# A change to a kernel

A Trainium2 kernel in Tile for eight cores. Each change is traced through the code before it is run; then its result is given, and at the end why.

## The inputs

From the reference program:

~~~python
D_MODEL = 1024
BATCH = 1
SEQ = 256
DEPTH = 1
HEAD_DIM = 64
MOBA_HEADS = D_MODEL // 128
MOBA_WIDTH = MOBA_HEADS * HEAD_DIM
DIFF_HEADS = D_MODEL // 256
DIFF_QK_WIDTH = DIFF_HEADS * 2 * HEAD_DIM
DIFF_VDIM = 2 * HEAD_DIM
DIFF_WIDTH = DIFF_HEADS * DIFF_VDIM
MIX_WIDTH = MOBA_WIDTH + DIFF_WIDTH
IN_WIDTH = 4 * MOBA_WIDTH + 2 * DIFF_QK_WIDTH + 2 * DIFF_WIDTH
MOBA_BLOCK = 256
MOBA_TOPK = 3
MOBA_QCHUNK = 32
DIFF_QBLOCK = 128
NORM_EPS = 1e-6
NEG_INF = -1e30
kernel_name = "hymba_moba_diffattn_alibi_block"
_drawn_inputs = setup_float32
def setup_float32(seed: int = 0) -> dict:
    key = jax.random.key(0)
    ks = jax.random.split(key, 13)
    f32 = jnp.float32
    nrm = lambda k, shape: jax.random.normal(k, shape, dtype=f32)
    return {
        "x": nrm(ks[0], (BATCH, SEQ, D_MODEL)),
        "norm_g": 1.0 + 0.02 * nrm(ks[1], (DEPTH, D_MODEL)),
        "w_in": nrm(ks[2], (DEPTH, D_MODEL, IN_WIDTH)) * D_MODEL ** -0.5,
        "moba_q_norm": 1.0 + 0.02 * nrm(ks[3], (DEPTH, HEAD_DIM)),
        "moba_k_norm": 1.0 + 0.02 * nrm(ks[4], (DEPTH, HEAD_DIM)),
        "diff_q_norm": 1.0 + 0.02 * nrm(ks[5], (DEPTH, HEAD_DIM)),
        "diff_k_norm": 1.0 + 0.02 * nrm(ks[6], (DEPTH, HEAD_DIM)),
        "lambda_q1": 0.1 * nrm(ks[7], (DEPTH, HEAD_DIM)),
        "lambda_k1": 0.1 * nrm(ks[8], (DEPTH, HEAD_DIM)),
        "lambda_q2": 0.1 * nrm(ks[9], (DEPTH, HEAD_DIM)),
        "lambda_k2": 0.1 * nrm(ks[10], (DEPTH, HEAD_DIM)),
        "diff_subln": 1.0 + 0.02 * nrm(ks[11], (DEPTH, DIFF_VDIM)),
        "w_out": nrm(ks[12], (DEPTH, MIX_WIDTH, D_MODEL)) * MIX_WIDTH ** -0.5,
    }
def setup_float32(seed=0):
    import zlib
    import numpy as np
    out = dict(_drawn_inputs(seed))
    spreads = {}
    factors = {'norm_g': 4.009,
     'moba_q_norm': 8.0,
     'moba_k_norm': 8.0,
     'diff_q_norm': 8.0,
     'diff_k_norm': 8.0,
     'lambda_q1': 25.992,
     'lambda_k1': 40.624,
     'lambda_q2': 21.78,
     'lambda_k2': 32.977,
     'diff_subln': 24.467}
    for name, (base, spread) in spreads.items():
        noise = np.random.default_rng([zlib.crc32(name.encode()), seed]).standard_normal(out[name].shape)
        drawn = base * np.exp(spread * noise) if base else spread * noise
        out[name] = __import__('jax').numpy.asarray(drawn.astype(out[name].dtype))
    for name, factor in factors.items():
        out[name] = (out[name] * factor).astype(out[name].dtype)
    return out
def setup_inputs():
    return {k: jnp.asarray(v).astype(jnp.bfloat16) for k, v in setup_float32(0).items()}
~~~

## The kernel

This version passes the check below.

~~~python
import numpy as np
import concourse.bass as bass
from concourse import mybir
BF = mybir.dt.bfloat16
F16 = mybir.dt.float16
F32 = mybir.dt.float32
ALU = mybir.AluOpType
ACT = mybir.ActivationFunctionType
AX = mybir.AxisListType
ET = mybir.EngineType
GROUPS = [list(range(8))]
EPS = 1e-6
LAMBDA_INIT = 0.2
NEG = -1e30
def input_shard_spec():
    return {
        "w_in": (None, None, "core_a"),
        "w_out": (None, None, ("core_a", "core_b", "hbm")),
    }
def _core_table():
    rows = np.zeros((8, 128, 8), np.float32)
    for i in range(8):
        f, j = divmod(i, 4)
        if f == 0:
            s0, s1 = 2.0 ** -(2 * j + 1), 2.0 ** -(2 * j + 2)
        else:
            s0 = s1 = 2.0 ** (-2.0 * (j + 1))
        rows[i, :, 0] = f
        rows[i, :, 1] = 1 - f
        rows[i, :, 2] = s0
        rows[i, :, 3] = s1
        rows[i, :, 4] = f / 128.0
        rows[i, :, 5] = f * EPS + (1 - f)
    return rows
def kernel(tc, ins, outs):
    nc = tc.nc
    table = nc.inline_tensor(_core_table(), name="core_table")
    with (
        tc.sbuf_pool(name="sb", bufs=1) as sb,
        tc.psum_pool(name="ps", bufs=1) as ps,
        tc.manual_schedule(engines={ET.PE, ET.Activation, ET.DVE, ET.SP, ET.Pool}),
    ):
        _body(tc, nc, ins, outs, table, sb, ps)
def _body(tc, nc, ins, outs, table, sb, ps):
    x, w_in, w_out, out = ins["x"], ins["w_in"], ins["w_out"], outs[0]
    V, S, P, T = nc.vector, nc.scalar, nc.gpsimd, nc.tensor
    x_sb = sb.tile([128, 2, 1024], BF, name="x_sb")
    for t in range(2):
        nc.sync.dma_start(out=x_sb[:, t, :], in_=x[0, t * 128:(t + 1) * 128, :])
    S.preload_act_table_set("natural_log_exp_and_others")
    g8 = sb.tile([128, 8], BF, name="g8")
    S.dma_start(out=g8[:], in_=ins["norm_g"][0].rearrange("(p c) -> p c", c=8))
    pid_a = S.partition_id()
    j_a = S.snap(pid_a % 4)
    pid_s = nc.sync.partition_id()
    j_s = nc.sync.snap(pid_s % 4)
    wv = w_in[0].rearrange("(p c) (s j e) -> p c s j e", c=8, s=4, j=4)
    w_sb = sb.tile([128, 4, 8, 128], BF, name="w_sb")
    def load_w(eng, j, s, c0, c1):
        eng.dma_start(out=w_sb[:, s, c0:c1, :], in_=wv[:, c0:c1, s, bass.ds(j, 1), :].rearrange("p c o e -> p c (o e)"))
    load_w(S, j_a, 1, 0, 8)
    load_w(nc.sync, j_s, 0, 0, 4)
    load_w(nc.sync, j_s, 0, 4, 8)
    load_w(nc.sync, j_s, 3, 0, 8)
    load_w(nc.sync, j_s, 2, 0, 8)
    wo = sb.tile([128, 8, 128], BF, name="wo")
    nc.sync.dma_start(out=wo[:], in_=w_out[0].rearrange("(r p) e -> p r e", p=128))
    zero = sb.tile([128, 128], BF, name="zero")
    V.memset(zero[:], 0.0)
    blk = sb.tile([128, 128], BF, name="blk")
    V.memset(blk[:], 0.0)
    V.memset(blk[0:64, 0:64], 1.0)
    V.memset(blk[64:128, 64:128], 1.0)
    ones = sb.tile([128, 128], BF, name="ones")
    V.memset(ones[:], 1.0)
    row1 = sb.tile([1, 128], F32, name="row1")
    V.memset(row1[:], 1.0)
    cb = sb.tile([128, 2], F32, name="cb")
    V.memset(cb[:, 0:1], EPS)
    V.memset(cb[:, 1:2], 64.0 * EPS)
    pid_v = V.partition_id()
    ident = sb.tile([128, 128], F16, name="ident")
    P.memset(ident[:], 1.0)
    P.affine_select(out=ident[:], in_=ident[:], pattern=[[-1, 128]], compare_op=ALU.is_equal, fill=0.0, base=0, channel_multiplier=1)
    rows = sb.tile([5, 128], BF, name="rows")
    for r, nm_ in enumerate(("moba_q_norm", "moba_k_norm", "diff_q_norm", "diff_k_norm")):
        P.dma_start(out=rows[r:r + 1, :].rearrange("o (h d) -> o h d", h=2), in_=ins[nm_][:, :].unsqueeze(1).to_broadcast([1, 2, 64]))
    P.dma_start(out=rows[4:5, :], in_=ins["diff_subln"][:, :])
    pid_p = P.partition_id()
    ct = sb.tile([128, 8], F32, name="ct")
    P.dma_start(out=ct[:], in_=table[bass.ds(pid_p, 1), :, :].rearrange("o p k -> (o p) k"))
    lamv = sb.tile([1, 4, 64], BF, name="lamv")
    for r, nm_ in enumerate(("lambda_q1", "lambda_k1", "lambda_q2", "lambda_k2")):
        P.dma_start(out=lamv[:, r, :], in_=ins[nm_][:, :])
    dist = sb.tile([128, 256], F32, name="dist")
    P.iota(dist[:], pattern=[[1, 256]], base=-128, channel_multiplier=-1, allow_small_or_imprecise_dtypes=True)
    bias = sb.tile([128, 2, 256], BF, name="bias")
    for c in range(2):
        P.tensor_scalar(out=bias[:, c, :], in0=dist[:], scalar1=ct[:, 2 + c:3 + c], scalar2=1.0, op0=ALU.mult, op1=ALU.mult)
        P.affine_select(out=bias[:, c, 128:256], in_=bias[:, c, 128:256], pattern=[[-1, 128]],
                        compare_op=ALU.is_ge, fill=NEG, base=0, channel_multiplier=1)
    warm_ps = ps.tile([128, 128], F32, name="warm_ps", tag="W")
    def warm(n):
        for _ in range(n):
            T.matmul(warm_ps[:], zero[:], zero[:], start=True, stop=True)
    warm(34)
    sp = sb.tile([128, 2, 2], F32, name="sp")
    junk = sb.tile([128, 2, 1024], BF, name="junk")
    rstd = sb.tile([128, 2], F32, name="rstd")
    xn = sb.tile([128, 2, 1024], F16, name="xn")
    xT = sb.tile([128, 8, 256], F16, name="xT")
    xT_ps = [ps.tile([128, 8, 128], F16, name=f"xT_ps{t}", tag=f"T{t}") for t in range(2)]
    g8f = sb.tile([128, 8], F32, name="g8f")
    for t in range(2):
        S.activation(junk[:, t, 0:512], x_sb[:, t, 0:512], ACT.Square, accum_out=sp[:, t, 0:1])
        V.scalar_tensor_tensor(out=junk[:, t, 512:1024], in0=x_sb[:, t, 512:1024], scalar=1.0 / 1024.0, in1=x_sb[:, t, 512:1024],
                               op0=ALU.mult, op1=ALU.mult, accum_out=sp[:, t, 1:2])
        V.tensor_scalar(out=sp[:, t, 1:2], in0=sp[:, t, 1:2], scalar1=EPS, scalar2=None, op0=ALU.add)
        S.activation(rstd[:, t:t + 1], sp[:, t, 0:1], ACT.Ln, scale=1.0 / 1024.0, bias=sp[:, t, 1:2])
        S.activation(rstd[:, t:t + 1], rstd[:, t:t + 1], ACT.Exp, scale=-0.5)
    V.tensor_copy(g8f[:], g8[:])
    for t in range(2):
        V.tensor_scalar(out=xn[:, t, :], in0=x_sb[:, t, :], scalar1=rstd[:, t:t + 1], scalar2=None, op0=ALU.mult)
    for t in range(2):
        xnv = xn[:, t, :].rearrange("p (d c) -> p c d", c=8)
        sl = slice(t * 128, (t + 1) * 128)
        for c in (0, 1, 2, 5, 6, 3, 4, 7):
            T.transpose(xT_ps[t][:, c, :], xnv[:, c, :], ident[:])
        for a, b in ((0, 3), (3, 5)):
            V.tensor_tensor(out=xT[:, a:b, sl], in0=xT_ps[t][:, a:b, :], in1=g8f[:, a:b].unsqueeze(2).to_broadcast([128, b - a, 128]), op=ALU.mult)
        for c in (5, 6, 7):
            S.activation(xT[:, c, sl], xT_ps[t][:, c, :], ACT.Copy, scale=g8f[:, c:c + 1])
    ORDER = (0, 1, 2, 5, 6, 3, 4, 7)
    small_ps = ps.tile([128, 8], F32, name="small_ps", tag="V")
    T.matmul(small_ps[:, 0:5], rows[:, :], ident[0:5, 0:5], start=True, stop=True)
    cols = sb.tile([128, 5], F32, name="cols")
    V.tensor_copy(cols[:], small_ps[:, 0:5])
    gains = sb.tile([128, 4], F32, name="gains")
    gqk = sb.tile([128, 1], F32, name="gqk")
    hgain = sb.tile([128, 1], F32, name="hgain")
    V.tensor_tensor(out=gains[:, 0:1], in0=cols[:, 0:1], in1=cols[:, 1:2], op=ALU.mult)
    V.tensor_tensor(out=gains[:, 1:2], in0=cols[:, 2:3], in1=cols[:, 3:4], op=ALU.mult)
    V.tensor_tensor(out=gains[:, 0:1], in0=gains[:, 0:1], in1=ct[:, 1:2], op=ALU.mult)
    V.scalar_tensor_tensor(out=gqk[:], in0=gains[:, 1:2], scalar=ct[:, 0:1], in1=gains[:, 0:1], op0=ALU.mult, op1=ALU.add)
    V.tensor_scalar(out=gains[:, 2:3], in0=cols[:, 4:5], scalar1=ct[:, 0:1], scalar2=(1.0 - LAMBDA_INIT), op0=ALU.mult, op1=ALU.mult)
    V.tensor_tensor(out=hgain[:], in0=gains[:, 2:3], in1=ct[:, 1:2], op=ALU.add)
    ss_ps = [ps.tile([128, 256], F32, name=f"ss_ps{i}", tag=("SS", "T0")[i]) for i in range(2)]
    sq = sb.tile([128, 2, 256], BF, name="sq")
    rs = sb.tile([128, 2, 256], F32, name="rs")
    kT = sb.tile([128, 256], F16, name="kT")
    qT = sb.tile([128, 256], F16, name="qT")
    k_ps = ps.tile([128, 256], F32, name="k_ps", tag="K")
    q_ps = ps.tile([128, 256], F32, name="q_ps", tag="Q")
    g_ps = ps.tile([128, 256], F32, name="g_ps", tag="G")
    def proj(pt, s, cs):
        for c in cs:
            T.matmul(pt[:], w_sb[:, s, c, :], xT[:, c, :], start=(c == cs[0] and pt_first[s]), stop=(c == cs[-1] and pt_last[s]))
    pt_first, pt_last = {1: True, 0: True, 3: True}, {1: True, 0: False, 3: False}
    proj(k_ps, 1, ORDER)
    S.activation(sq[:, 0, :], k_ps[:], ACT.Square)
    proj(q_ps, 0, (0, 1, 2, 3))
    T.matmul(ss_ps[0][:], blk[:], sq[:, 0, :], start=True, stop=True)
    S.activation(rs[:, 0, :], ss_ps[0][:], ACT.Ln, scale=1.0 / 64.0, bias=cb[:, 0:1])
    S.activation(rs[:, 0, :], rs[:, 0, :], ACT.Exp, scale=-0.5)
    V.scalar_tensor_tensor(out=kT[:], in0=k_ps[:], scalar=gqk[:, 0:1], in1=rs[:, 0, :], op0=ALU.mult, op1=ALU.mult)
    pt_first[0], pt_last[0] = False, True
    proj(q_ps, 0, (4, 5, 6, 7))
    S.activation(sq[:, 1, :], q_ps[:], ACT.Square)
    proj(g_ps, 3, (0, 1, 2, 3))
    T.matmul(ss_ps[1][:], blk[:], sq[:, 1, :], start=True, stop=True)
    S.activation(rs[:, 1, :], ss_ps[1][:], ACT.Ln, scale=1.0, bias=cb[:, 1:2])
    S.activation(rs[:, 1, :], rs[:, 1, :], ACT.Exp, scale=-0.5)
    V.tensor_tensor(out=qT[:], in0=q_ps[:], in1=rs[:, 1, :], op=ALU.mult)
    s_ps, p_sb = {}, {}
    for t in (0, 1):
        kn = 128 * (t + 1)
        p_sb[t] = sb.tile([128, 2, 256], F16, name=f"p_sb{t}")
        for c in range(2):
            s_ps[t, c] = ps.tile([128, 256], F32, name=f"s{t}{c}", tag=("T1", "SS", "T0", "K")[2 * t + c])
    def score_bias(t, c):
        kn = 128 * (t + 1)
        T.matmul(s_ps[t, c][:, 0:kn], ident[:], bias[:, c, 256 - kn:256], start=True, stop=False)
    def score(t, c):
        kn = 128 * (t + 1)
        T.matmul(s_ps[t, c][:, 0:kn], qT[c * 64:(c + 1) * 64, t * 128:(t + 1) * 128], kT[c * 64:(c + 1) * 64, 0:kn], start=False, stop=True)
    score_bias(0, 0)
    score_bias(0, 1)
    pt_first[3], pt_last[3] = False, True
    proj(g_ps, 3, (4, 5, 6, 7))
    ga = sb.tile([128, 256], F32, name="ga")
    gs = sb.tile([128, 256], F32, name="gs")
    S.activation(ga[:], g_ps[:], ACT.Abs)
    S.activation(ga[:], ga[:], ACT.Exp, scale=-1.0)
    S.activation(ga[:], ga[:], ACT.Ln, bias=1.0)
    score_bias(1, 0)
    score_bias(1, 1)
    for t, c in ((0, 0), (0, 1), (1, 0), (1, 1)):
        score(t, c)
    lj = sb.tile([1, 2, 64], F32, name="lj")
    ld = sb.tile([1, 2], F32, name="ld")
    le = sb.tile([1, 2], F32, name="le")
    nl1 = sb.tile([1, 1], F32, name="nl1")
    lv = lamv[:].rearrange("p (h o) d -> p h o d", o=2)
    P.tensor_tensor(out=lj[:], in0=lv[:, :, 0, :], in1=lv[:, :, 1, :], op=ALU.mult)
    V.reduce_sum(ld[:], lj[:], axis=AX.X)
    S.activation(le[:], ld[:], ACT.Exp)
    P.tensor_scalar(out=nl1[:], in0=le[:, 1:2], scalar1=le[:, 0:1], scalar2=-LAMBDA_INIT, op0=ALU.subtract, op1=ALU.add)
    T.matmul(small_ps[:, 5:6], row1[:], nl1[:], start=True, stop=True)
    v_ps = ps.tile([128, 2, 128], F32, name="v_ps", tag="W")
    vs = sb.tile([128, 2, 2, 128], BF, name="vs")
    for t in range(2):
        for c in range(8):
            T.matmul(v_ps[:, t, :], xT[:, c, t * 128:(t + 1) * 128], w_sb[:, 2, c, :], start=(c == 0), stop=(c == 7))
    nm = sb.tile([128, 2, 2], F32, name="nm")
    rsum = sb.tile([128, 2, 2], F32, name="rsum")
    for t in (0, 1):
        kn = 128 * (t + 1)
        for c in range(2):
            V.tensor_reduce(out=nm[:, t, c:c + 1], in_=s_ps[t, c][:, 0:kn], axis=AX.X, op=ALU.max, negate=True)
            S.activation(p_sb[t][:, c, 0:kn], s_ps[t, c][:, 0:kn], ACT.Exp, bias=nm[:, t, c:c + 1], accum_out=rsum[:, t, c:c + 1])
    al = sb.tile([128, 4], F32, name="al")
    nlam = sb.tile([128, 1], F32, name="nlam")
    inv = sb.tile([128, 1], F32, name="inv")
    oeps = sb.tile([128, 1], F32, name="oeps")
    alt = sb.tile([128, 2, 2, 64], F32, name="alt")
    V.tensor_tensor(out=nlam[:], in0=small_ps[:, 5:6], in1=ct[:, 0:1], op=ALU.mult)
    V.tensor_scalar(out=inv[:], in0=nlam[:], scalar1=-1.0, scalar2=1.0, op0=ALU.mult, op1=ALU.max)
    V.tensor_tensor(out=inv[:], in0=inv[:], in1=nlam[:], op=ALU.max)
    V.reciprocal(inv[:], inv[:])
    P.tensor_copy(al[:, 0:1], inv[:])
    P.tensor_tensor(out=al[:, 1:2], in0=inv[:], in1=ct[:, 0:1], op=ALU.mult)
    P.tensor_tensor(out=al[:, 2:3], in0=nlam[:], in1=inv[:], op=ALU.mult)
    P.tensor_tensor(out=al[:, 3:4], in0=al[:, 2:3], in1=ct[:, 1:2], op=ALU.add)
    for i in range(4):
        P.tensor_copy(alt[:, i // 2, i % 2, :], al[:, i:i + 1].to_broadcast([128, 64]))
    P.tensor_tensor(out=oeps[:], in0=inv[:], in1=inv[:], op=ALU.mult)
    P.tensor_tensor(out=oeps[:], in0=oeps[:], in1=ct[:, 5:6], op=ALU.mult)
    pT_ps = [ps.tile([128, 2, 2, 128], F16, name=f"pT_ps{t}", tag=("Q", "V")[t]) for t in range(2)]
    pT = [sb.tile([128, 2, 2, 128], F16, name=f"pT{t}") for t in range(2)]
    def norm_transpose(t, c):
        kn = 128 * (t + 1)
        V.reciprocal(rsum[:, t, c:c + 1], rsum[:, t, c:c + 1])
        V.tensor_scalar(out=p_sb[t][:, c, 0:kn], in0=p_sb[t][:, c, 0:kn], scalar1=rsum[:, t, c:c + 1], scalar2=None, op0=ALU.mult)
        for kb in range(t + 1):
            T.transpose(pT_ps[t][:, c, kb, :], p_sb[t][:, c, kb * 128:(kb + 1) * 128], ident[:])
    norm_transpose(0, 0)
    norm_transpose(0, 1)
    V.tensor_copy(pT[0][:, :, 0, :], pT_ps[0][:, :, 0, :])
    norm_transpose(1, 0)
    norm_transpose(1, 1)
    for c in range(2):
        V.tensor_tensor(out=vs[:, c, :, :], in0=v_ps[:], in1=alt[:, c, :, :].rearrange("p h d -> p (h d)").unsqueeze(1).to_broadcast([128, 2, 128]), op=ALU.mult)
    S.copy(pT[1][:], pT_ps[1][:])
    V.scalar_tensor_tensor(out=ga[:], in0=g_ps[:], scalar=0.0, in1=ga[:], op0=ALU.min, op1=ALU.subtract)
    S.activation(ga[:], ga[:], ACT.Exp)
    V.tensor_tensor(out=gs[:], in0=g_ps[:], in1=ga[:], op=ALU.mult)
    every = [sb.tile([128, 8, 128], BF, name=f"every{t}") for t in range(2)]
    yall = [sb.tile([128, 8, 128], BF, name=f"yall{t}") for t in range(2)]
    osq = sb.tile([128, 2, 128], BF, name="osq")
    og = sb.tile([128, 2, 128], F32, name="og")
    ors = sb.tile([128, 2, 128], F32, name="ors")
    mixT = [sb.tile([128, 128], BF, name=f"mixT{t}") for t in range(2)]
    y = [sb.tile([128, 128], BF, name=f"y{t}") for t in range(2)]
    with tc.collective(replica_groups=GROUPS, shared_outs=[b[:] for b in every + yall], sems=4) as cc:
        for t in range(2):
            o_ps = ps.tile([128, 128], F32, name=f"o_ps{t}", tag=("T1", "T0")[t])
            n = 2 * (t + 1)
            for i in range(n):
                c, kb = i % 2, i // 2
                T.matmul(o_ps[:], vs[:, c, kb, :], pT[t][:, c, kb, :], start=(i == 0), stop=(i == n - 1))
            S.activation(osq[:, t, :], o_ps[:], ACT.Square)
            V.scalar_tensor_tensor(out=og[:, t, :], in0=o_ps[:], scalar=hgain[:, 0:1], in1=gs[:, t * 128:(t + 1) * 128], op0=ALU.mult, op1=ALU.mult)
            os_ps = ps.tile([128, 128], F32, name=f"os_ps{t}", tag=("SS", "K")[t])
            T.matmul(os_ps[:], ones[:], osq[:, t, :], start=True, stop=True)
            S.activation(ors[:, t, :], os_ps[:], ACT.Ln, scale=ct[:, 4:5], bias=oeps[:, 0:1])
            S.activation(ors[:, t, :], ors[:, t, :], ACT.Exp, scale=-0.5)
            V.tensor_tensor(out=mixT[t][:], in0=og[:, t, :], in1=ors[:, t, :], op=ALU.mult)
            inc = cc.remote_dma_broadcast_einops(every[t][:], mixT[t][:], remote_sem=cc.sems[t], repeat="R p f -> S p R f")
        for t in range(2):
            cc.wait_inc(cc.sems[t], inc, acquire=[every[t][:]])
            y_ps = ps.tile([128, 128], F32, name=f"y_ps{t}", tag=("Q", "V")[t])
            for r in range(8):
                T.matmul(y_ps[:], every[t][:, r, :], wo[:, r, :], start=(r == 0), stop=(r == 7))
            V.tensor_tensor(out=y[t][:], in0=y_ps[:], in1=x_sb[:, t, bass.ds(pid_v * 128, 128)], op=ALU.add)
            inc = cc.remote_dma_broadcast_einops(yall[t][:], y[t][:], remote_sem=cc.sems[2 + t], repeat="R p f -> S p R f")
        for t in range(2):
            cc.wait_inc(cc.sems[2 + t], inc, acquire=[yall[t][:]])
    for t in range(2):
        nc.sync.dma_start(out=out[0, t * 128:(t + 1) * 128, :], in_=yall[t][:].rearrange("p r e -> p (r e)"))
~~~

## The check

Each version is built for the chip and then run in the instruction-level simulator with its race detector on. The run must end, and the outputs must be finite and agree with the reference within bounds. A version can fail by a data race, a semaphore race, a deadlock, NaN or inf, wrong values, a read of memory that it has not written, or a refusal by the build. The simulator fills memory that was never written with NaN and refuses most reads of bytes that still belong to an earlier tile. Tile gives a tile its slot at its first write; tiles of one tag take their slots in the order in which the code first writes them, while other ready work may be reordered; a deadlock over slots is found when the kernel is built.

## Change 1, to the kernel above

~~~diff
--- before.py
+++ after.py
@@ -4,6 +4,7 @@
 BF = mybir.dt.bfloat16
 F16 = mybir.dt.float16
 F32 = mybir.dt.float32
+F32R = mybir.dt.float32r
 ALU = mybir.AluOpType
 ACT = mybir.ActivationFunctionType
 AX = mybir.AxisListType
@@ -44,25 +45,30 @@
 def _body(tc, nc, ins, outs, table, sb, ps):
     x, w_in, w_out, out = ins["x"], ins["w_in"], ins["w_out"], outs[0]
     V, S, P, T = nc.vector, nc.scalar, nc.gpsimd, nc.tensor
+    S.preload_act_table_set("natural_log_exp_and_others")
     x_sb = sb.tile([128, 2, 1024], BF, name="x_sb")
     for t in range(2):
         nc.sync.dma_start(out=x_sb[:, t, :], in_=x[0, t * 128:(t + 1) * 128, :])
-    S.preload_act_table_set("natural_log_exp_and_others")
     g8 = sb.tile([128, 8], BF, name="g8")
-    S.dma_start(out=g8[:], in_=ins["norm_g"][0].rearrange("(p c) -> p c", c=8))
+    nc.sync.dma_start(out=g8[:], in_=ins["norm_g"][0].rearrange("(p c) -> p c", c=8))
+    lamv = sb.tile([1, 4, 64], BF, name="lamv")
+    for r, nm_ in enumerate(("lambda_q1", "lambda_k1", "lambda_q2", "lambda_k2")):
+        nc.sync.dma_start(out=lamv[:, r, :], in_=ins[nm_][:, :])
     pid_a = S.partition_id()
     j_a = S.snap(pid_a % 4)
     pid_s = nc.sync.partition_id()
     j_s = nc.sync.snap(pid_s % 4)
     wv = w_in[0].rearrange("(p c) (s j e) -> p c s j e", c=8, s=4, j=4)
-    w_sb = sb.tile([128, 4, 8, 128], BF, name="w_sb")
-    def load_w(eng, j, s, c0, c1):
-        eng.dma_start(out=w_sb[:, s, c0:c1, :], in_=wv[:, c0:c1, s, bass.ds(j, 1), :].rearrange("p c o e -> p c (o e)"))
-    load_w(S, j_a, 1, 0, 8)
-    load_w(nc.sync, j_s, 0, 0, 4)
-    load_w(nc.sync, j_s, 0, 4, 8)
-    load_w(nc.sync, j_s, 3, 0, 8)
-    load_w(nc.sync, j_s, 2, 0, 8)
+    wqk = sb.tile([128, 2, 8, 128], BF, name="wqk")
+    wvg = sb.tile([128, 8, 2, 128], BF, name="wvg")
+    def load_w(eng, j, s, dst):
+        eng.dma_start(out=dst, in_=wv[:, :, s, bass.ds(j, 1), :].rearrange("p c o e -> p c (o e)"))
+    load_w(S, j_a, 1, wqk[:, 1, :, :])
+    load_w(S, j_a, 0, wqk[:, 0, :, :])
+    ct = sb.tile([128, 8], F32, name="ct")
+    nc.sync.dma_start(out=ct[:], in_=table[bass.ds(pid_s, 1), :, :].rearrange("o p k -> (o p) k"))
+    load_w(nc.sync, j_s, 2, wvg[:, :, 0, :])
+    load_w(nc.sync, j_s, 3, wvg[:, :, 1, :])
     wo = sb.tile([128, 8, 128], BF, name="wo")
     nc.sync.dma_start(out=wo[:], in_=w_out[0].rearrange("(r p) e -> p r e", p=128))
     zero = sb.tile([128, 128], BF, name="zero")
@@ -71,8 +77,6 @@
     V.memset(blk[:], 0.0)
     V.memset(blk[0:64, 0:64], 1.0)
     V.memset(blk[64:128, 64:128], 1.0)
-    ones = sb.tile([128, 128], BF, name="ones")
-    V.memset(ones[:], 1.0)
     row1 = sb.tile([1, 128], F32, name="row1")
     V.memset(row1[:], 1.0)
     cb = sb.tile([128, 2], F32, name="cb")
@@ -86,143 +90,161 @@
     for r, nm_ in enumerate(("moba_q_norm", "moba_k_norm", "diff_q_norm", "diff_k_norm")):
         P.dma_start(out=rows[r:r + 1, :].rearrange("o (h d) -> o h d", h=2), in_=ins[nm_][:, :].unsqueeze(1).to_broadcast([1, 2, 64]))
     P.dma_start(out=rows[4:5, :], in_=ins["diff_subln"][:, :])
-    pid_p = P.partition_id()
-    ct = sb.tile([128, 8], F32, name="ct")
-    P.dma_start(out=ct[:], in_=table[bass.ds(pid_p, 1), :, :].rearrange("o p k -> (o p) k"))
-    lamv = sb.tile([1, 4, 64], BF, name="lamv")
-    for r, nm_ in enumerate(("lambda_q1", "lambda_k1", "lambda_q2", "lambda_k2")):
-        P.dma_start(out=lamv[:, r, :], in_=ins[nm_][:, :])
     dist = sb.tile([128, 256], F32, name="dist")
     P.iota(dist[:], pattern=[[1, 256]], base=-128, channel_multiplier=-1, allow_small_or_imprecise_dtypes=True)
+    P.affine_select(out=dist[:, 128:256], in_=dist[:, 128:256], pattern=[[-1, 128]], compare_op=ALU.is_ge, fill=NEG, base=0, channel_multiplier=1)
     bias = sb.tile([128, 2, 256], BF, name="bias")
     for c in range(2):
         P.tensor_scalar(out=bias[:, c, :], in0=dist[:], scalar1=ct[:, 2 + c:3 + c], scalar2=1.0, op0=ALU.mult, op1=ALU.mult)
-        P.affine_select(out=bias[:, c, 128:256], in_=bias[:, c, 128:256], pattern=[[-1, 128]],
-                        compare_op=ALU.is_ge, fill=NEG, base=0, channel_multiplier=1)
-    warm_ps = ps.tile([128, 128], F32, name="warm_ps", tag="W")
-    def warm(n):
-        for _ in range(n):
-            T.matmul(warm_ps[:], zero[:], zero[:], start=True, stop=True)
-    warm(34)
-    sp = sb.tile([128, 2, 2], F32, name="sp")
-    junk = sb.tile([128, 2, 1024], BF, name="junk")
-    rstd = sb.tile([128, 2], F32, name="rstd")
-    xn = sb.tile([128, 2, 1024], F16, name="xn")
-    xT = sb.tile([128, 8, 256], F16, name="xT")
-    xT_ps = [ps.tile([128, 8, 128], F16, name=f"xT_ps{t}", tag=f"T{t}") for t in range(2)]
-    g8f = sb.tile([128, 8], F32, name="g8f")
-    for t in range(2):
-        S.activation(junk[:, t, 0:512], x_sb[:, t, 0:512], ACT.Square, accum_out=sp[:, t, 0:1])
-        V.scalar_tensor_tensor(out=junk[:, t, 512:1024], in0=x_sb[:, t, 512:1024], scalar=1.0 / 1024.0, in1=x_sb[:, t, 512:1024],
-                               op0=ALU.mult, op1=ALU.mult, accum_out=sp[:, t, 1:2])
-        V.tensor_scalar(out=sp[:, t, 1:2], in0=sp[:, t, 1:2], scalar1=EPS, scalar2=None, op0=ALU.add)
-        S.activation(rstd[:, t:t + 1], sp[:, t, 0:1], ACT.Ln, scale=1.0 / 1024.0, bias=sp[:, t, 1:2])
-        S.activation(rstd[:, t:t + 1], rstd[:, t:t + 1], ACT.Exp, scale=-0.5)
-    V.tensor_copy(g8f[:], g8[:])
-    for t in range(2):
-        V.tensor_scalar(out=xn[:, t, :], in0=x_sb[:, t, :], scalar1=rstd[:, t:t + 1], scalar2=None, op0=ALU.mult)
-    for t in range(2):
-        xnv = xn[:, t, :].rearrange("p (d c) -> p c d", c=8)
-        sl = slice(t * 128, (t + 1) * 128)
-        for c in (0, 1, 2, 5, 6, 3, 4, 7):
-            T.transpose(xT_ps[t][:, c, :], xnv[:, c, :], ident[:])
-        for a, b in ((0, 3), (3, 5)):
-            V.tensor_tensor(out=xT[:, a:b, sl], in0=xT_ps[t][:, a:b, :], in1=g8f[:, a:b].unsqueeze(2).to_broadcast([128, b - a, 128]), op=ALU.mult)
-        for c in (5, 6, 7):
-            S.activation(xT[:, c, sl], xT_ps[t][:, c, :], ACT.Copy, scale=g8f[:, c:c + 1])
-    ORDER = (0, 1, 2, 5, 6, 3, 4, 7)
-    small_ps = ps.tile([128, 8], F32, name="small_ps", tag="V")
-    T.matmul(small_ps[:, 0:5], rows[:, :], ident[0:5, 0:5], start=True, stop=True)
-    cols = sb.tile([128, 5], F32, name="cols")
-    V.tensor_copy(cols[:], small_ps[:, 0:5])
-    gains = sb.tile([128, 4], F32, name="gains")
-    gqk = sb.tile([128, 1], F32, name="gqk")
-    hgain = sb.tile([128, 1], F32, name="hgain")
-    V.tensor_tensor(out=gains[:, 0:1], in0=cols[:, 0:1], in1=cols[:, 1:2], op=ALU.mult)
-    V.tensor_tensor(out=gains[:, 1:2], in0=cols[:, 2:3], in1=cols[:, 3:4], op=ALU.mult)
-    V.tensor_tensor(out=gains[:, 0:1], in0=gains[:, 0:1], in1=ct[:, 1:2], op=ALU.mult)
-    V.scalar_tensor_tensor(out=gqk[:], in0=gains[:, 1:2], scalar=ct[:, 0:1], in1=gains[:, 0:1], op0=ALU.mult, op1=ALU.add)
-    V.tensor_scalar(out=gains[:, 2:3], in0=cols[:, 4:5], scalar1=ct[:, 0:1], scalar2=(1.0 - LAMBDA_INIT), op0=ALU.mult, op1=ALU.mult)
-    V.tensor_tensor(out=hgain[:], in0=gains[:, 2:3], in1=ct[:, 1:2], op=ALU.add)
-    ss_ps = [ps.tile([128, 256], F32, name=f"ss_ps{i}", tag=("SS", "T0")[i]) for i in range(2)]
-    sq = sb.tile([128, 2, 256], BF, name="sq")
-    rs = sb.tile([128, 2, 256], F32, name="rs")
-    kT = sb.tile([128, 256], F16, name="kT")
-    qT = sb.tile([128, 256], F16, name="qT")
-    k_ps = ps.tile([128, 256], F32, name="k_ps", tag="K")
-    q_ps = ps.tile([128, 256], F32, name="q_ps", tag="Q")
-    g_ps = ps.tile([128, 256], F32, name="g_ps", tag="G")
-    def proj(pt, s, cs):
-        for c in cs:
-            T.matmul(pt[:], w_sb[:, s, c, :], xT[:, c, :], start=(c == cs[0] and pt_first[s]), stop=(c == cs[-1] and pt_last[s]))
-    pt_first, pt_last = {1: True, 0: True, 3: True}, {1: True, 0: False, 3: False}
-    proj(k_ps, 1, ORDER)
-    S.activation(sq[:, 0, :], k_ps[:], ACT.Square)
-    proj(q_ps, 0, (0, 1, 2, 3))
-    T.matmul(ss_ps[0][:], blk[:], sq[:, 0, :], start=True, stop=True)
-    S.activation(rs[:, 0, :], ss_ps[0][:], ACT.Ln, scale=1.0 / 64.0, bias=cb[:, 0:1])
-    S.activation(rs[:, 0, :], rs[:, 0, :], ACT.Exp, scale=-0.5)
-    V.scalar_tensor_tensor(out=kT[:], in0=k_ps[:], scalar=gqk[:, 0:1], in1=rs[:, 0, :], op0=ALU.mult, op1=ALU.mult)
-    pt_first[0], pt_last[0] = False, True
-    proj(q_ps, 0, (4, 5, 6, 7))
-    S.activation(sq[:, 1, :], q_ps[:], ACT.Square)
-    proj(g_ps, 3, (0, 1, 2, 3))
-    T.matmul(ss_ps[1][:], blk[:], sq[:, 1, :], start=True, stop=True)
-    S.activation(rs[:, 1, :], ss_ps[1][:], ACT.Ln, scale=1.0, bias=cb[:, 1:2])
-    S.activation(rs[:, 1, :], rs[:, 1, :], ACT.Exp, scale=-0.5)
-    V.tensor_tensor(out=qT[:], in0=q_ps[:], in1=rs[:, 1, :], op=ALU.mult)
-    s_ps, p_sb = {}, {}
-    for t in (0, 1):
-        kn = 128 * (t + 1)
-        p_sb[t] = sb.tile([128, 2, 256], F16, name=f"p_sb{t}")
-        for c in range(2):
-            s_ps[t, c] = ps.tile([128, 256], F32, name=f"s{t}{c}", tag=("T1", "SS", "T0", "K")[2 * t + c])
-    def score_bias(t, c):
-        kn = 128 * (t + 1)
-        T.matmul(s_ps[t, c][:, 0:kn], ident[:], bias[:, c, 256 - kn:256], start=True, stop=False)
-    def score(t, c):
-        kn = 128 * (t + 1)
-        T.matmul(s_ps[t, c][:, 0:kn], qT[c * 64:(c + 1) * 64, t * 128:(t + 1) * 128], kT[c * 64:(c + 1) * 64, 0:kn], start=False, stop=True)
-    score_bias(0, 0)
-    score_bias(0, 1)
-    pt_first[3], pt_last[3] = False, True
-    proj(g_ps, 3, (4, 5, 6, 7))
-    ga = sb.tile([128, 256], F32, name="ga")
-    gs = sb.tile([128, 256], F32, name="gs")
-    S.activation(ga[:], g_ps[:], ACT.Abs)
-    S.activation(ga[:], ga[:], ACT.Exp, scale=-1.0)
-    S.activation(ga[:], ga[:], ACT.Ln, bias=1.0)
-    score_bias(1, 0)
-    score_bias(1, 1)
-    for t, c in ((0, 0), (0, 1), (1, 0), (1, 1)):
-        score(t, c)
     lj = sb.tile([1, 2, 64], F32, name="lj")
     ld = sb.tile([1, 2], F32, name="ld")
     le = sb.tile([1, 2], F32, name="le")
     nl1 = sb.tile([1, 1], F32, name="nl1")
     lv = lamv[:].rearrange("p (h o) d -> p h o d", o=2)
     P.tensor_tensor(out=lj[:], in0=lv[:, :, 0, :], in1=lv[:, :, 1, :], op=ALU.mult)
+    wps = ps.tile([128, 512], F32, name="wps", tag="W")
+    warm_ps, small_ps = wps[:, 0:128], wps[:, 128:136]
+    def warm(n):
+        for _ in range(n):
+            T.matmul(warm_ps, zero[:], zero[:], start=True, stop=True)
+    warm(34)
+    sp = sb.tile([128, 2, 2], F32, name="sp")
+    junk = sb.tile([128, 2, 1024], BF, name="junk")
+    rstd = sb.tile([128, 2], F32, name="rstd")
+    diag = sb.tile([128, 2, 128], BF, name="diag")
+    xT = sb.tile([128, 8, 256], F16, name="xT")
+    xa_ps = [ps.tile([128, 4, 128], F32, name=f"xa_ps{t}", tag=f"A{t}") for t in range(2)]
+    xb_ps = [ps.tile([128, 4, 128], F32, name=f"xb_ps{t}", tag=f"B{t}") for t in range(2)]
+    g8f = sb.tile([128, 8], F32, name="g8f")
+    CUT = (624, 512)
+    def sumsq_act(t):
+        S.activation(junk[:, t, 0:CUT[t]], x_sb[:, t, 0:CUT[t]], ACT.Square, accum_out=sp[:, t, 0:1])
+        S.activation(rstd[:, t:t + 1], sp[:, t, 0:1], ACT.Ln, scale=1.0 / 1024.0, bias=sp[:, t, 1:2])
+        S.activation(rstd[:, t:t + 1], rstd[:, t:t + 1], ACT.Exp, scale=-0.5)
+    def sumsq_dve(t):
+        V.scalar_tensor_tensor(out=junk[:, t, CUT[t]:1024], in0=x_sb[:, t, CUT[t]:1024], scalar=1.0 / 1024.0, in1=x_sb[:, t, CUT[t]:1024],
+                               op0=ALU.mult, op1=ALU.mult, accum_out=sp[:, t, 1:2])
+        V.tensor_scalar(out=sp[:, t, 1:2], in0=sp[:, t, 1:2], scalar1=EPS, scalar2=None, op0=ALU.add)
+    def mkdiag(t):
+        V.tensor_scalar(out=diag[:, t, :], in0=ident[:], scalar1=rstd[:, t:t + 1], scalar2=None, op0=ALU.mult)
+    def x_transpose(t):
+        xv = x_sb[:, t, :].rearrange("p (d c) -> p c d", c=8)
+        for c in (0, 1, 2, 3, 5, 6, 4, 7):
+            dst = xa_ps[t][:, c, :] if c < 4 else xb_ps[t][:, c - 4, :]
+            T.matmul(dst, xv[:, c, :], diag[:, t, :], start=True, stop=True)
+    def x_evac_dve(t):
+        sl = slice(t * 128, (t + 1) * 128)
+        V.tensor_tensor(out=xT[:, 0:4, sl], in0=xa_ps[t][:], in1=g8f[:, 0:4].unsqueeze(2).to_broadcast([128, 4, 128]), op=ALU.mult)
+        V.tensor_scalar(out=xT[:, 4, sl], in0=xb_ps[t][:, 0, :], scalar1=g8f[:, 4:5], scalar2=None, op0=ALU.mult)
+    def x_evac_act(t):
+        sl = slice(t * 128, (t + 1) * 128)
+        for c in (5, 6, 7):
+            S.activation(xT[:, c, sl], xb_ps[t][:, c - 4, :], ACT.Copy, scale=g8f[:, c:c + 1])
+    sumsq_act(0)
+    sumsq_dve(0)
+    V.tensor_copy(g8f[:], g8[:])
+    sumsq_act(1)
+    mkdiag(0)
+    sumsq_dve(1)
+    x_transpose(0)
+    warm(8)
+    x_evac_act(0)
+    V.tensor_tensor(out=xT[:, 0:4, 0:128], in0=xa_ps[0][:], in1=g8f[:, 0:4].unsqueeze(2).to_broadcast([128, 4, 128]), op=ALU.mult)
+    mkdiag(1)
+    V.tensor_scalar(out=xT[:, 4, 0:128], in0=xb_ps[0][:, 0, :], scalar1=g8f[:, 4:5], scalar2=None, op0=ALU.mult)
+    x_transpose(1)
+    x_evac_act(1)
+    x_evac_dve(1)
+    kq_ps = ps.tile([128, 2, 256], F32, name="kq_ps", tag="C")
+    ORDER = (5, 6, 0, 1, 2, 3, 7, 4)
+    def proj_t(s, t):
+        sl = slice(t * 128, (t + 1) * 128)
+        for c in ORDER:
+            T.matmul(kq_ps[:, s, sl], wqk[:, s, c, :], xT[:, c, sl], start=(c == ORDER[0]), stop=(c == ORDER[-1]))
+    proj_t(1, 0)
+    T.matmul(small_ps[:, 0:5], rows[:, :], ident[0:5, 0:5], start=True, stop=True)
+    cols = sb.tile([128, 5], F32, name="cols")
+    gains = sb.tile([128, 4], F32, name="gains")
+    gqk = sb.tile([128, 1], F32, name="gqk")
+    hgain = sb.tile([128, 1], F32, name="hgain")
+    V.tensor_copy(cols[:], small_ps[:, 0:5])
+    V.tensor_tensor(out=gains[:, 0:1], in0=cols[:, 0:1], in1=cols[:, 1:2], op=ALU.mult)
+    V.tensor_tensor(out=gains[:, 1:2], in0=cols[:, 2:3], in1=cols[:, 3:4], op=ALU.mult)
+    V.tensor_scalar(out=gains[:, 2:3], in0=cols[:, 4:5], scalar1=ct[:, 0:1], scalar2=(1.0 - LAMBDA_INIT), op0=ALU.mult, op1=ALU.mult)
+    V.tensor_tensor(out=gains[:, 0:1], in0=gains[:, 0:1], in1=ct[:, 1:2], op=ALU.mult)
+    V.tensor_tensor(out=hgain[:], in0=gains[:, 2:3], in1=ct[:, 1:2], op=ALU.add)
+    V.scalar_tensor_tensor(out=gqk[:], in0=gains[:, 1:2], scalar=ct[:, 0:1], in1=gains[:, 0:1], op0=ALU.mult, op1=ALU.add)
     V.reduce_sum(ld[:], lj[:], axis=AX.X)
+    proj_t(1, 1)
+    ss_ps = ps.tile([128, 2, 256], F32, name="ss_ps", tag="E")
+    sq = sb.tile([128, 2, 256], BF, name="sq")
+    rs = sb.tile([128, 2, 256], F32, name="rs")
+    kT = sb.tile([128, 256], F16, name="kT")
+    qT = sb.tile([128, 256], F16, name="qT")
+    TS = (slice(0, 128), slice(128, 256))
+    S.activation(sq[:, 1, :], kq_ps[:, 1, :], ACT.Square)
+    proj_t(0, 0)
+    T.matmul(ss_ps[:, 1, :], blk[:], sq[:, 1, :], start=True, stop=True)
+    proj_t(0, 1)
+    S.activation(sq[:, 0, TS[0]], kq_ps[:, 0, TS[0]], ACT.Square)
+    S.activation(rs[:, 1, :], ss_ps[:, 1, :], ACT.Ln, scale=1.0 / 64.0, bias=cb[:, 0:1])
+    S.activation(sq[:, 0, TS[1]], kq_ps[:, 0, TS[1]], ACT.Square)
+    S.activation(rs[:, 1, :], rs[:, 1, :], ACT.Exp, scale=-0.5)
+    T.matmul(ss_ps[:, 0, TS[0]], blk[:], sq[:, 0, TS[0]], start=True, stop=True)
+    T.matmul(ss_ps[:, 0, TS[1]], blk[:], sq[:, 0, TS[1]], start=True, stop=True)
+    V.scalar_tensor_tensor(out=kT[:], in0=kq_ps[:, 1, :], scalar=gqk[:, 0:1], in1=rs[:, 1, :], op0=ALU.mult, op1=ALU.mult)
+    for t in range(2):
+        S.activation(rs[:, 0, TS[t]], ss_ps[:, 0, TS[t]], ACT.Ln, scale=1.0, bias=cb[:, 1:2])
+        S.activation(rs[:, 0, TS[t]], rs[:, 0, TS[t]], ACT.Exp, scale=-0.5)
+        V.tensor_tensor(out=qT[:, TS[t]], in0=kq_ps[:, 0, TS[t]], in1=rs[:, 0, TS[t]], op=ALU.mult)
     S.activation(le[:], ld[:], ACT.Exp)
     P.tensor_scalar(out=nl1[:], in0=le[:, 1:2], scalar1=le[:, 0:1], scalar2=-LAMBDA_INIT, op0=ALU.subtract, op1=ALU.add)
+    s_ps = [ps.tile([128, 2, 128 * (t + 1)], F32, name=f"s_ps{t}", tag=f"A{t}") for t in range(2)]
+    p_sb = [sb.tile([128, 2, 128 * (t + 1)], F16, name=f"p_sb{t}") for t in range(2)]
+    def score_bias(t, c):
+        T.matmul(s_ps[t][:, c, :], ident[:], bias[:, c, 128 - t * 128:256], start=True, stop=False)
+    def score(t, c):
+        kn = 128 * (t + 1)
+        T.matmul(s_ps[t][:, c, :], qT[c * 64:(c + 1) * 64, TS[t]], kT[c * 64:(c + 1) * 64, 0:kn], start=False, stop=True)
+    for t in range(2):
+        for c in range(2):
+            score_bias(t, c)
+    vg_ps = ps.tile([128, 2, 256], F32, name="vg_ps", tag="D")
+    def proj_vg(t):
+        for c in range(8):
+            T.matmul(vg_ps[:, t, :], xT[:, c, TS[t]], wvg[:, c, :, :].rearrange("p s e -> p (s e)"), start=(c == 0), stop=(c == 7))
+    score(0, 0)
+    score(0, 1)
+    score(1, 0)
+    score(1, 1)
+    proj_vg(0)
+    proj_vg(1)
     T.matmul(small_ps[:, 5:6], row1[:], nl1[:], start=True, stop=True)
-    v_ps = ps.tile([128, 2, 128], F32, name="v_ps", tag="W")
-    vs = sb.tile([128, 2, 2, 128], BF, name="vs")
-    for t in range(2):
-        for c in range(8):
-            T.matmul(v_ps[:, t, :], xT[:, c, t * 128:(t + 1) * 128], w_sb[:, 2, c, :], start=(c == 0), stop=(c == 7))
+    gm = sb.tile([128, 2, 128], F32, name="gm")
+    gs = sb.tile([128, 2, 128], F32, name="gs")
     nm = sb.tile([128, 2, 2], F32, name="nm")
     rsum = sb.tile([128, 2, 2], F32, name="rsum")
-    for t in (0, 1):
-        kn = 128 * (t + 1)
-        for c in range(2):
-            V.tensor_reduce(out=nm[:, t, c:c + 1], in_=s_ps[t, c][:, 0:kn], axis=AX.X, op=ALU.max, negate=True)
-            S.activation(p_sb[t][:, c, 0:kn], s_ps[t, c][:, 0:kn], ACT.Exp, bias=nm[:, t, c:c + 1], accum_out=rsum[:, t, c:c + 1])
+    dg = sb.tile([128, 2, 2, 128], F16, name="dg")
+    pT_ps = [ps.tile([128, 2, t + 1, 128], F32, name=f"pT_ps{t}", tag=f"B{t}") for t in range(2)]
+    pT = [sb.tile([128, 2, t + 1, 128], F16, name=f"pT{t}") for t in range(2)]
+    def softmax(t, c):
+        V.tensor_reduce(out=nm[:, t, c:c + 1], in_=s_ps[t][:, c, :], axis=AX.X, op=ALU.max, negate=True)
+        S.activation(p_sb[t][:, c, :], s_ps[t][:, c, :], ACT.Exp, bias=nm[:, t, c:c + 1], accum_out=rsum[:, t, c:c + 1])
+    def norm_transpose(t, c):
+        V.reciprocal(rsum[:, t, c:c + 1], rsum[:, t, c:c + 1])
+        V.tensor_scalar(out=dg[:, t, c, :], in0=ident[:], scalar1=rsum[:, t, c:c + 1], scalar2=None, op0=ALU.mult)
+        for kb in range(t + 1):
+            T.matmul(pT_ps[t][:, c, kb, :], p_sb[t][:, c, kb * 128:(kb + 1) * 128], dg[:, t, c, :], start=True, stop=True)
     al = sb.tile([128, 4], F32, name="al")
     nlam = sb.tile([128, 1], F32, name="nlam")
     inv = sb.tile([128, 1], F32, name="inv")
     oeps = sb.tile([128, 1], F32, name="oeps")
     alt = sb.tile([128, 2, 2, 64], F32, name="alt")
+    vs = sb.tile([128, 2, 2, 128], BF, name="vs")
+    softmax(0, 0)
+    softmax(0, 1)
+    softmax(1, 0)
+    softmax(1, 1)
     V.tensor_tensor(out=nlam[:], in0=small_ps[:, 5:6], in1=ct[:, 0:1], op=ALU.mult)
     V.tensor_scalar(out=inv[:], in0=nlam[:], scalar1=-1.0, scalar2=1.0, op0=ALU.mult, op1=ALU.max)
     V.tensor_tensor(out=inv[:], in0=inv[:], in1=nlam[:], op=ALU.max)
@@ -235,53 +257,54 @@
         P.tensor_copy(alt[:, i // 2, i % 2, :], al[:, i:i + 1].to_broadcast([128, 64]))
     P.tensor_tensor(out=oeps[:], in0=inv[:], in1=inv[:], op=ALU.mult)
     P.tensor_tensor(out=oeps[:], in0=oeps[:], in1=ct[:, 5:6], op=ALU.mult)
-    pT_ps = [ps.tile([128, 2, 2, 128], F16, name=f"pT_ps{t}", tag=("Q", "V")[t]) for t in range(2)]
-    pT = [sb.tile([128, 2, 2, 128], F16, name=f"pT{t}") for t in range(2)]
-    def norm_transpose(t, c):
-        kn = 128 * (t + 1)
-        V.reciprocal(rsum[:, t, c:c + 1], rsum[:, t, c:c + 1])
-        V.tensor_scalar(out=p_sb[t][:, c, 0:kn], in0=p_sb[t][:, c, 0:kn], scalar1=rsum[:, t, c:c + 1], scalar2=None, op0=ALU.mult)
-        for kb in range(t + 1):
-            T.transpose(pT_ps[t][:, c, kb, :], p_sb[t][:, c, kb * 128:(kb + 1) * 128], ident[:])
     norm_transpose(0, 0)
     norm_transpose(0, 1)
-    V.tensor_copy(pT[0][:, :, 0, :], pT_ps[0][:, :, 0, :])
+    V.tensor_scalar(out=gm[:], in0=vg_ps[:, :, 128:256], scalar1=-40.0, scalar2=None, op0=ALU.max)
+    S.activation(gm[:], gm[:], ACT.Exp, scale=-1.0)
+    S.activation(gm[:], gm[:], ACT.Ln, bias=1.0)
+    S.activation(gm[:], gm[:], ACT.Exp, scale=-1.0)
+    V.tensor_copy(pT[0][:], pT_ps[0][:])
     norm_transpose(1, 0)
     norm_transpose(1, 1)
     for c in range(2):
-        V.tensor_tensor(out=vs[:, c, :, :], in0=v_ps[:], in1=alt[:, c, :, :].rearrange("p h d -> p (h d)").unsqueeze(1).to_broadcast([128, 2, 128]), op=ALU.mult)
-    S.copy(pT[1][:], pT_ps[1][:])
-    V.scalar_tensor_tensor(out=ga[:], in0=g_ps[:], scalar=0.0, in1=ga[:], op0=ALU.min, op1=ALU.subtract)
-    S.activation(ga[:], ga[:], ACT.Exp)
-    V.tensor_tensor(out=gs[:], in0=g_ps[:], in1=ga[:], op=ALU.mult)
+        V.tensor_tensor(out=vs[:, c, :, :], in0=vg_ps[:, :, 0:128], in1=alt[:, c, :, :].rearrange("p h d -> p (h d)").unsqueeze(1).to_broadcast([128, 2, 128]), op=ALU.mult)
+    V.tensor_copy(pT[1][:, 0, :, :], pT_ps[1][:, 0, :, :])
+    S.copy(pT[1][:, 1, :, :], pT_ps[1][:, 1, :, :])
+    V.tensor_tensor(out=gs[:], in0=vg_ps[:, :, 128:256], in1=gm[:], op=ALU.mult)
     every = [sb.tile([128, 8, 128], BF, name=f"every{t}") for t in range(2)]
     yall = [sb.tile([128, 8, 128], BF, name=f"yall{t}") for t in range(2)]
     osq = sb.tile([128, 2, 128], BF, name="osq")
-    og = sb.tile([128, 2, 128], F32, name="og")
-    ors = sb.tile([128, 2, 128], F32, name="ors")
+    og = sb.tile([128, 2, 128], F32R, name="og")
+    oss = sb.tile([128, 2], F32, name="oss")
+    od = sb.tile([128, 2, 128], F32R, name="od")
     mixT = [sb.tile([128, 128], BF, name=f"mixT{t}") for t in range(2)]
     y = [sb.tile([128, 128], BF, name=f"y{t}") for t in range(2)]
+    o_ps = ps.tile([128, 2, 128], F32, name="o_ps", tag="E")
+    m_ps = ps.tile([128, 2, 128], F32, name="m_ps", tag="C")
+    y_ps = ps.tile([128, 2, 128], F32, name="y_ps", tag="A0")
+    def values(t):
+        n = 2 * (t + 1)
+        for i in range(n):
+            c, kb = i // (t + 1), i % (t + 1)
+            T.matmul(o_ps[:, t, :], pT[t][:, c, kb, :], vs[:, c, kb, :], start=(i == 0), stop=(i == n - 1))
+        S.activation(osq[:, t, :], o_ps[:, t, :], ACT.Square, accum_out=oss[:, t:t + 1])
+        V.tensor_tensor(out=og[:, t, :], in0=o_ps[:, t, :], in1=gs[:, t, :], op=ALU.mult)
+        S.activation(oss[:, t:t + 1], oss[:, t:t + 1], ACT.Ln, scale=ct[:, 4:5], bias=oeps[:, 0:1])
+        S.activation(oss[:, t:t + 1], oss[:, t:t + 1], ACT.Exp, scale=-0.5)
+        V.tensor_scalar(out=od[:, t, :], in0=ident[:], scalar1=oss[:, t:t + 1], scalar2=None, op0=ALU.mult)
+    def mix(t):
+        T.matmul(m_ps[:, t, :], og[:, t, :], od[:, t, :], start=True, stop=True)
+        V.tensor_scalar(out=mixT[t][:], in0=m_ps[:, t, :], scalar1=hgain[:, 0:1], scalar2=None, op0=ALU.mult)
     with tc.collective(replica_groups=GROUPS, shared_outs=[b[:] for b in every + yall], sems=4) as cc:
         for t in range(2):
-            o_ps = ps.tile([128, 128], F32, name=f"o_ps{t}", tag=("T1", "T0")[t])
-            n = 2 * (t + 1)
-            for i in range(n):
-                c, kb = i % 2, i // 2
-                T.matmul(o_ps[:], vs[:, c, kb, :], pT[t][:, c, kb, :], start=(i == 0), stop=(i == n - 1))
-            S.activation(osq[:, t, :], o_ps[:], ACT.Square)
-            V.scalar_tensor_tensor(out=og[:, t, :], in0=o_ps[:], scalar=hgain[:, 0:1], in1=gs[:, t * 128:(t + 1) * 128], op0=ALU.mult, op1=ALU.mult)
-            os_ps = ps.tile([128, 128], F32, name=f"os_ps{t}", tag=("SS", "K")[t])
-            T.matmul(os_ps[:], ones[:], osq[:, t, :], start=True, stop=True)
-            S.activation(ors[:, t, :], os_ps[:], ACT.Ln, scale=ct[:, 4:5], bias=oeps[:, 0:1])
-            S.activation(ors[:, t, :], ors[:, t, :], ACT.Exp, scale=-0.5)
-            V.tensor_tensor(out=mixT[t][:], in0=og[:, t, :], in1=ors[:, t, :], op=ALU.mult)
+            values(t)
+            mix(t)
             inc = cc.remote_dma_broadcast_einops(every[t][:], mixT[t][:], remote_sem=cc.sems[t], repeat="R p f -> S p R f")
         for t in range(2):
             cc.wait_inc(cc.sems[t], inc, acquire=[every[t][:]])
-            y_ps = ps.tile([128, 128], F32, name=f"y_ps{t}", tag=("Q", "V")[t])
             for r in range(8):
-                T.matmul(y_ps[:], every[t][:, r, :], wo[:, r, :], start=(r == 0), stop=(r == 7))
-            V.tensor_tensor(out=y[t][:], in0=y_ps[:], in1=x_sb[:, t, bass.ds(pid_v * 128, 128)], op=ALU.add)
+                T.matmul(y_ps[:, t, :], every[t][:, r, :], wo[:, r, :], start=(r == 0), stop=(r == 7))
+            V.tensor_tensor(out=y[t][:], in0=y_ps[:, t, :], in1=x_sb[:, t, bass.ds(pid_v * 128, 128)], op=ALU.add)
             inc = cc.remote_dma_broadcast_einops(yall[t][:], y[t][:], remote_sem=cc.sems[2 + t], repeat="R p f -> S p R f")
         for t in range(2):
             cc.wait_inc(cc.sems[2 + t], inc, acquire=[yall[t][:]])
~~~

### Trace

1. The hunks, in order.
   - `F32R` is added.
   - The loads of `g8`, `lamv` and `ct` move to the SP queue. `w_sb` splits into `wqk` [128,2,8,128] and `wvg` [128,8,2,128]. `ones` goes.
   - The causal `affine_select` moves from `bias` to `dist`. The `lj` product moves up. `wps` (tag W) now holds `warm_ps` and `small_ps`.
   - The x norm becomes `sumsq_act`, `sumsq_dve`, `mkdiag` and `x_transpose`, touching `sp`, `rstd`, `diag`, and `xa_ps`/`xb_ps` on tags A0, A1, B0, B1.
   - Projections share `kq_ps` (tag C), and norms share `ss_ps` (tag E).
   - Scores become `s_ps[t]` [128,2,128(t+1)], tags A0 and A1, one tile for both c. V and gate share `vg_ps` (tag D).
   - Softmax keeps `p_sb` unnormalised and multiplies by `dg`; `pT_ps` is F32 on tags B0 and B1.
   - The gate is clamped at -40. The output norm uses `oss`, `od` and `og` in F32R. `o_ps`, `m_ps` and `y_ps` take tags E, C and A0.

2. Loads. Does every new name have a writer before its reader? `ct` is loaded on SP with `pid_s`, defined above it; its first reader is the later `P.tensor_scalar` into `bias`. `lamv` is written in four rows before `lv` is used. `wqk[:, 1]`, `wqk[:, 0]`, `wvg[:, :, 0, :]` and `wvg[:, :, 1, :]` are all loaded before projection, with s = 1, 0, 2, 3. These close on the quoted writes.

3. Mask. In `dist[:, 128:256]` the filled entries become -1e30, then are scaled by a slope between 2^-8 and 0.5 (the table gives s0, s1 from 2^-1 down to 2^-8). The least magnitude is about 4e27, finite in BF and still a mask. Closed.

4. PSUM space. Tags W, A0, A1, B0, B1, C, D and E make eight. The largest tiles are 4·128·4 = 2·256·4 = 2048 B, one bank each. Eight banks fit exactly. Reuse of A0 runs `xa_ps0`, `s_ps0`, `y_ps`, first written in that order; B0 runs `xb_ps0`, `pT_ps0`; C runs `kq_ps`, `m_ps`; E runs `ss_ps`, `o_ps`. The earlier tile's reads precede the later tile's first write in each case. No slot cycle appears.

5. RMS statistics. In the old loop the sequence for each t was Square with `accum_out=sp[:, t, 0:1]`, the DVE product with `accum_out=sp[:, t, 1:2]`, the `EPS` add, and then the Ln. The new calls are:
   `sumsq_act(0)`
   `sumsq_dve(0)`.
   Inside the first stand three ACT instructions, the second being `S.activation(rstd[:, t:t + 1], sp[:, t, 0:1], ACT.Ln, scale=1.0 / 1024.0, bias=sp[:, t, 1:2])`.
   Who has written `sp[:, 0, 1:2]` when that line is traced? The only writers are the two in `sumsq_dve`: the `accum_out=sp[:, t, 1:2]` and the `tensor_scalar` that adds EPS. Both are traced after the Ln.

6. Can a dependency save it? Tile takes its read and write dependencies from the traced order. At the Ln, the only earlier writer in `sp` is the Square, on column 0. The Ln therefore waits for that write and for nothing on column 1. The later DVE write of `sp[:, 0, 1:2]` becomes a write after a read, so it is held until the Ln has read. The tile has its slot from the Square's accumulator write, so the address exists, but the bytes of column 1 were never written. Nothing earlier in the body touches `sp`: there is no memset of it.

7. Trip t = 1. `sumsq_act(1)` is traced after `sumsq_dve(0)` and before `sumsq_dve(1)`. The write from t = 0 covered `sp[:, 0, 1:2]`, not `sp[:, 1, 1:2]`. The second trip reads unwritten bytes too. Order of ready work cannot cure either trip, since the tracked dependency points from the read to the write.

8. Consequence. The bias of the Ln is NaN filler on all 128 partitions. If the run continued, `rstd` would be NaN, then `diag`, then every column of `xT` through the matmul against `diag`. The first fault is the read itself.

9. Remaining places: `kq_ps` and `vg_ps`. Four groups share the bank of `kq_ps`, but each is opened and closed before the next on PE, so a later `start=True` clears bits of finished sums only. The ACT Square reading `kq_ps[:, 1, :]` beside PE's writes of `proj_t(0, 0)` is in one tensor, and Tile serializes same-bank pairs of engines. Closed.

10. Scores. The loop traces `score_bias(0, 0)`, `score_bias(0, 1)`, both `start=True, stop=False`, into columns 0:128 and 128:256 of one bank. Is the first group still open at the second start? Yes: `score(0, 0)` with `start=False` comes after. The Trainium skill's PSUM page states that a first matmul clears the written bits of the whole 2 KiB bank across its quadrants. The second bias clears the bits of c = 0, and `score(0, 0)` then overwrites the bias instead of adding. For t = 1 the same happens to columns 0:256 of `s_ps[1]`. The c = 0 branch loses its mask and ALiBi. That is a second fault, met later than step 7.

11. Softmax and transposes. `dg` is `ident` times 1/`rsum`; each matmul has F16 operands and closes its own group. `rsum` is written by the Exp before the reciprocal, because `softmax` calls precede `norm_transpose` calls. Closed.

12. Gate. With the clamp at -40, exp(40) is about 2e17 and Ln of that is 40; the last Exp gives the sigmoid. It stays finite.

13. Output norm. `values` swaps the operands, so tokens lie on partitions and `oss` is a row sum along the free dimension, which fits `accum_out`. `og` and `od` are both F32R, written by DVE. Whether the builder has further rules for that dtype, the Trainium skill does not say. `mix` transposes back so `hgain` again lies on the partition axis. Each read has its writer above it.

14. Weighing. Step 5 is certain on every schedule and comes near the kernel's start: the Ln reads `sp[:, t, 1:2]` before its first write in both trips. Step 10 is also certain but needs the run to get past the projections. The forecast is a failure by a read of memory that was never written, which would show as NaN if the read itself were let through.

Verdict before the run: it reads memory that it has not written, or goes out of bounds (chance of passing: 2 in 100).

### Result

The version read memory that it had not written, or went out of bounds.

~~~text
concourse.bass_interp.WorkerFailure: Worker process crashed during simulation: 1 (exit code 1), 2 (exit code 1), 3 (exit code 1), 4 (exit code 1), 5 (exit code 1), 6 (exit code 1), 7 (exit code 1), 8 (exit code 1)
Worker 1 raised RuntimeError: Attempt to read data for sbuf tensor sp_197 (id: 25) accessed memory that's uninitialized
(The other workers' errors are in this exception's `raised`, and on stderr.)
~~~

## Trying a fix

Steps 5 to 7 hold: the uninitialized sbuf tensor sp_197 is `sp`, whose column 1 the Ln in `sumsq_act` reads before `sumsq_dve` writes it. Each `sumsq_dve(t)` must precede `sumsq_act(t)`. Step 10's clearing of the written bits holds too, by the PSUM page: each bias and score pair must close before its bank's next start.

~~~diff
--- before.py
+++ after.py
@@ -141,10 +141,10 @@
         for c in (5, 6, 7):
             S.activation(xT[:, c, sl], xb_ps[t][:, c - 4, :], ACT.Copy, scale=g8f[:, c:c + 1])
+    sumsq_dve(0)
     sumsq_act(0)
-    sumsq_dve(0)
     V.tensor_copy(g8f[:], g8[:])
-    sumsq_act(1)
     mkdiag(0)
     sumsq_dve(1)
+    sumsq_act(1)
     x_transpose(0)
     warm(8)
@@ -210,12 +210,9 @@
         for c in range(2):
             score_bias(t, c)
+            score(t, c)
     vg_ps = ps.tile([128, 2, 256], F32, name="vg_ps", tag="D")
     def proj_vg(t):
         for c in range(8):
             T.matmul(vg_ps[:, t, :], xT[:, c, TS[t]], wvg[:, c, :, :].rearrange("p s e -> p (s e)"), start=(c == 0), stop=(c == 7))
-    score(0, 0)
-    score(0, 1)
-    score(1, 0)
-    score(1, 1)
     proj_vg(0)
     proj_vg(1)
~~~

Both columns of `sp[:, t, :]` now have a writer traced before the Ln, and the order within ACT and within DVE is unchanged. Each score adds onto its own bias while its bits are set, so the mask survives. No tile or bank is added. What remains is what the crash hid: the F32R matmul in `mix`, and rounding of `rstd` to BF in `diag`, which q and k largely cancel in their norms. A pass is likely. Chance of passing: 85 in 100.

The patched version failed with a data race.

~~~text
concourse.bass_interp.WorkerRaceCondition: Worker process crashed during simulation: 1 (exit code 1), 2 (exit code 1), 3 (exit code 1), 4 (exit code 1), 5 (exit code 1), 6 (exit code 1), 7 (exit code 1), 8 (exit code 1)
Worker 1 raised bass_rust.PsumBankConflict: PSUM bank conflict (core 0): PE WRITE(s_ps0_322) and the earlier PE WRITE(s_ps0_322) both use PSUM bank 1, partitions 0-31, and nothing orders them: the earlier instruction is PE instruction #192 and engine PE is only synchronized with PE instructions through #188. PSUM collision: two Tensor Engine matmuls from different row tiles (stationary operands at SBUF partitions 0 and 64, tiling mode 64x128) write the same PSUM bank quadrant (partitions 0-127 and 0-127) without ordering. The PE array runs different row tiles of one tiling mode concurrently; o [cut]
[cut]
~~~

### A second try, on top of the first

The first fault is gone: the read of `sp` no longer shows, and the race that it hid does. The cut message names two PE writes of `s_ps0_322` in bank 1, from stationary operands at partitions 0 and 64, mode 64x128. The earlier is PE instruction #192; PE is synchronized only through #188. `score(t, c)` takes `qT[c * 64:(c + 1) * 64, ...]`, so `score(0, 0)` and `score(0, 1)` are those row tiles, and change 1 put both in the one tile `s_ps[0]`. To the detector the bias matmul between them orders nothing. `s_ps[1]` repeats the slip. A repair must give each c its own bank. `B0` and `B1` are free between `xb_ps` and `pT_ps`, and every `softmax` precedes `norm_transpose`, so c = 1 can go there.

~~~diff
--- before.py
+++ after.py
@@ -200,11 +200,11 @@
     S.activation(le[:], ld[:], ACT.Exp)
     P.tensor_scalar(out=nl1[:], in0=le[:, 1:2], scalar1=le[:, 0:1], scalar2=-LAMBDA_INIT, op0=ALU.subtract, op1=ALU.add)
-    s_ps = [ps.tile([128, 2, 128 * (t + 1)], F32, name=f"s_ps{t}", tag=f"A{t}") for t in range(2)]
+    s_ps = [[ps.tile([128, 128 * (t + 1)], F32, name=f"s_ps{t}{c}", tag=f"{'AB'[c]}{t}") for c in range(2)] for t in range(2)]
     p_sb = [sb.tile([128, 2, 128 * (t + 1)], F16, name=f"p_sb{t}") for t in range(2)]
     def score_bias(t, c):
-        T.matmul(s_ps[t][:, c, :], ident[:], bias[:, c, 128 - t * 128:256], start=True, stop=False)
+        T.matmul(s_ps[t][c][:], ident[:], bias[:, c, 128 - t * 128:256], start=True, stop=False)
     def score(t, c):
         kn = 128 * (t + 1)
-        T.matmul(s_ps[t][:, c, :], qT[c * 64:(c + 1) * 64, TS[t]], kT[c * 64:(c + 1) * 64, 0:kn], start=False, stop=True)
+        T.matmul(s_ps[t][c][:], qT[c * 64:(c + 1) * 64, TS[t]], kT[c * 64:(c + 1) * 64, 0:kn], start=False, stop=True)
     for t in range(2):
         for c in range(2):
@@ -226,6 +226,6 @@
     pT = [sb.tile([128, 2, t + 1, 128], F16, name=f"pT{t}") for t in range(2)]
     def softmax(t, c):
-        V.tensor_reduce(out=nm[:, t, c:c + 1], in_=s_ps[t][:, c, :], axis=AX.X, op=ALU.max, negate=True)
-        S.activation(p_sb[t][:, c, :], s_ps[t][:, c, :], ACT.Exp, bias=nm[:, t, c:c + 1], accum_out=rsum[:, t, c:c + 1])
+        V.tensor_reduce(out=nm[:, t, c:c + 1], in_=s_ps[t][c][:], axis=AX.X, op=ALU.max, negate=True)
+        S.activation(p_sb[t][:, c, :], s_ps[t][c][:], ACT.Exp, bias=nm[:, t, c:c + 1], accum_out=rsum[:, t, c:c + 1])
     def norm_transpose(t, c):
         V.reciprocal(rsum[:, t, c:c + 1], rsum[:, t, c:c + 1])
~~~

Four score tiles now lie in A0, B0, A1 and B1, so the row tiles at partitions 0 and 64 never share a bank. The tags still number eight, one bank each. B0 runs `xb_ps0`, `s_ps01`, `pT_ps0`, and each earlier tile is read before the next is written, so no slot cycle arises. The remaining risk lies past this point: the F32R matmul in `mix`, and the final tolerance. Chance of passing: 88 in 100.

The patched version passed the check.

The pass bears the last patch out, but not each hunk alone; the patched version was not run on a chip. It cures the fault and gives up the shared score tile for both c. "A repair must give each c its own bank" is too strong: ordering the two row tiles' writes would do. With separate banks, the first try's interleaving is more order than needed: `score_bias(0, 1)` stands behind `score(0, 0)` in the queue.

## Why change 1 failed

Tile takes dependencies from the traced order, a rule of its programming model: a read traced before every write of its bytes waits for none of them. The old loop protected these lines, since it traced both DVE statements on `sp[:, t, 1:2]` before the Ln.

The second fault is in change 1 too. The Trainium skill's PSUM page states that different row tiles may not write one PSUM bank at the same time and that software has to keep them apart. Tile gives two TensorE writes only queue order, which does not do that. Before the change each `s_ps[t, c]` had its own tag, and so its own bank.

A chip would be harmed too (not run): the bias would be whatever the SBUF held, since Tile makes the later write wait for the read, so `rstd` and all of `xT` would be wrong.

The trace in hindsight. The forecast was right, by the true cause. Steps 5 to 7 decided it.

Step 10 is supported by the PSUM page, but no run tested it: the first ended before the scores, and the first try had already paired each bias with its score. The trace looked at the bits of the shared bank and missed its row tiles, which the second message reports. Step 13 left open whether the builder has further rules for F32R; the patched version passed with those lines unchanged, so both the build and the values were accepted.

To carry over. When inline statements are gathered into per-engine helper functions, check for each helper call that every operand from another engine's helper, here the Ln's `bias`, is written by a call traced earlier. When PSUM tiles are merged into one bank, check both the open accumulation groups and the start partitions of the matmuls' stationary operands.
